# Two-layer network mixing gated recurrence, pooling and latent attention, with normalization

A Trainium2 kernel in Tile, and a series of changes to it. Each change is traced through the code, then its result is given.

Each of the two layers normalizes four chunks of 512 columns, splits them into F16 high and low halves, and multiplies them by split input weights in three passes (`PASSES`). The products feed a gated linear recurrence, a pooling branch and causal attention, whose score blocks pass through `queue` before their value matmuls; `outproj` then adds the scaled output projection to the residual. Side generators held in `side` are advanced by `tick()`, so weight loading, normalization and output projection are issued between the main matmuls. Tiles share tagged slots, such as seven `t` slots in SBUF and one `sm` bank in PSUM, and dependencies follow the order in which the code issues accesses to a tile. The last chunk of the last layer stays in SBUF and is finished in two half-width pieces, while that layer's other chunks reach `final` through `xdr`.

## The inputs

The reference program's inputs, by name, type and shape:

~~~text
x: float32 [1, 2048, 1024]
norm_g: float32 [2, 1024]
w_in: float32 [2, 1024, 2336]
conv_w: float32 [2, 4, 384]
conv_b: float32 [2, 384]
w_rg: float32 [2, 6, 64, 64]
b_rg: float32 [2, 384]
w_ig: float32 [2, 6, 64, 64]
b_ig: float32 [2, 384]
lru_lambda: float32 [2, 384]
q_norm_g: float32 [2, 384]
w_uq: float32 [2, 384, 576]
kv_norm_g: float32 [2, 256]
w_ukv: float32 [2, 256, 768]
w_pool: float32 [2, 4, 64, 64]
pool_scale: float32 [2, 256]
w_out: float32 [2, 1024, 1024]
final_norm_g: float32 [1024]
~~~

## The kernel

This version passes the check below. Parts that the changes do not touch are left out, as marked.

~~~python
import numpy as np
import concourse.bacc as bacc
import concourse.bass as bass
import concourse.tile as tile
from concourse import mybir
from concourse.bass_utils import run_bass_kernel_spmd
F32 = mybir.dt.float32
F32R = mybir.dt.float32r
F16 = mybir.dt.float16
BF16 = mybir.dt.bfloat16
I32 = mybir.dt.int32
AF = mybir.ActivationFunctionType
ALU = mybir.AluOpType
AX = mybir.AxisListType
PSUM = bass.MemoryType.PSUM
DRAM = bass.MemoryType.DRAM
L = 2
D = 1024
S = 2048
C = 512
NC = S // C
KD = D // 128
EPS = 1e-6
LN64 = float(np.log(64.0))
QK_SCALE = float(96.0 ** -0.5)
NZW = 6
LASTC = ((0, 256), (256, 512))
RATES = (6, 5, 4)
WARM = 34
PT = 4
YG = 3
NL = 15
BANKS = {"mm": 3, "ax": 2, "sm": 1, "po": 1, "su": 1}
PAR = {}
NPAR = 0
for _n, _w in (("ng", 16), ("prm", 48), ("kg", 4), ("qg", 6), ("pscl", 4), ("fg", 8), ("rcnt", 34)):
    PAR[_n] = (NPAR, _w)
    NPAR += _w
RUNITS = [((0, c), (1, c)) for c in range(NC)] + [((2, c), (2, c + 1)) for c in range(0, NC, 2)]
MAGIC = float(0x5F3759DF)
def body(nc, tc, a, ctx):
    pool = lambda name, side, **kw: tc.tile_pool(name=name, bufs=1, side=side, reuse_waits="tile", **kw)
    cst = ctx.enter_context(pool("cst", "left"))
    big = ctx.enter_context(pool("big", "left"))
    zwp = ctx.enter_context(pool("zwp", "left"))
    tp = ctx.enter_context(pool("tp", "left"))
    psum = ctx.enter_context(tc.tile_pool(name="psum", bufs=1, space=PSUM))
    dram = ctx.enter_context(tc.tile_pool(name="dram", bufs=1, space=DRAM))
    zwt = [zwp.tile([128, 3 * 2048], F16, name=f"zw{i}") for i in range(2)]
    def T(name):
        return tp.tile([128, 512], F32, tag="t", bufs=7, name=name)
    def PS(tag, name):
        return psum.tile([128, 512], F32, tag=tag, bufs=BANKS[tag], name=name)
    def dbg(key, shape):
        if key in a:
            return a[key]
        return dram.tile(shape, F32, name=key)
    idh = cst.tile([128, 128], F16, name="idh")
    idb = cst.tile([128, 128], BF16, name="idb")
    mkk = cst.tile([128, 128], BF16, name="mkk")
    mkq = cst.tile([128, 512], BF16, name="mkq")
    ones = cst.tile([128, 128], F32, name="ones")
    on16 = cst.tile([128, 32], F16, name="on16")
    junk = cst.tile([128, 512], BF16, name="junk")
    tiny = cst.tile([128, 2], F32, name="tiny")
    gp = cst.tile([128, L, 3, 4], F32, name="gp")
    par = cst.tile([128, NPAR], F32, name="par")
    gs = cst.tile([128, L, KD], F32, name="gs")
    hsc = cst.tile([128, L, 2], F32, name="hsc")
    hinv = cst.tile([128, L], F32, name="hinv")
    gsq = cst.tile([128, L], F32, name="gsq")
    def view(name, *shape):
        o, n = PAR[name]
        v = par[:, o : o + n]
        if len(shape) == 2:
            return v.rearrange("p (a b) -> p a b", a=shape[0])
        if len(shape) == 3:
            return v.rearrange("p (a b c) -> p a b c", a=shape[0], b=shape[1])
        return v
    ng, prm, kg, qg = view("ng", L, KD), view("prm", L, 3, 8), view("kg", L, 2), view("qg", L, 3)
    pscl, fg, rcnt = view("pscl", L, 2), view("fg", KD), view("rcnt", 2, 17)
    nc.vector.memset(ones[:], 1.0)
    nc.vector.memset(on16[:], 1.0)
    nc.vector.memset(tiny[:, 0:1], 1e-30)
    nc.vector.memset(tiny[:, 1:2], LN64)
    nc.vector.memset(mkq[:], 0.0)
    def masks():
        idf = T("idf")
        nc.sync.dma_start(idf[:, 0:384], a["masks"])
        nc.vector.tensor_copy(idh[:], idf[:, 0:128])
        nc.vector.tensor_copy(idb[:], idf[:, 0:128])
        nc.vector.tensor_copy(mkq[:, 384:512], idf[:, 128:256])
        nc.vector.tensor_copy(mkk[:], idf[:, 256:384])
    def gate_params(room):
        o, n = PAR["prm"]
        nc.sync.dma_start(room[:, 0:n], a["par"][:, o : o + n])
        pr = room[:, 0:n].rearrange("p (a b c) -> p a b c", a=L, b=3)
        nc.vector.tensor_scalar(gp[:, :, :, 0:2], pr[:, :, :, 5:7], 0.5, None, ALU.mult)
# ... lines 99 to 101 left out
        nc.scalar.activation(w_, lam, AF.Abs)
        nc.scalar.activation(e_, w_, AF.Exp, scale=-1.0)
        nc.vector.tensor_scalar(q_, e_, 2.0, None, ALU.add)
        nc.vector.reciprocal(q_, q_)
# ... lines 106 to 116 left out
        nc.vector.tensor_scalar(gp[:, :, :, 3:4], m_, 2.0, None, ALU.mult)
    side = []
    clock = [0]
    def step(item):
        try:
            item[0] = clock[0] + max(1, next(item[1]))
        except StopIteration:
            side.remove(item)
    def spawn(gen):
        item = [clock[0], gen]
        side.append(item)
        step(item)
    def tick():
        clock[0] += 1
        for item in list(side):
            if item[0] <= clock[0]:
                step(item)
    def pow2(ss, out):
        hb = tp.tile([128, 2], I32, tag="p2h", bufs=4, name="hb")
        o = out.bitcast(I32)
        if ss.shape[1] > 1:
            nc.vector.tensor_reduce(out[:, 0:1], ss, AX.X, ALU.add)
            ss = out[:, 0:1]
        nc.vector.tensor_scalar(o[:, 0:1], ss.bitcast(I32), 24, None, ALU.logical_shift_right)
        nc.vector.tensor_scalar(hb[:, 0:1], o[:, 0:1], -1.0, 203.0, ALU.mult, ALU.add)
        nc.vector.tensor_scalar(hb[:, 1:2], o[:, 0:1], 51.0, None, ALU.add)
        nc.vector.tensor_scalar(o, hb[:], 23, None, ALU.logical_shift_left)
    def gains():
        ps = PS("sm", "pp")
        for l in range(L):
            nc.scalar.activation(junk[:, 0:KD], ng[:, l, :], AF.Square, accum_out=gsq[:, l : l + 1])
        nc.tensor.matmul(ps[:, 0:L], ones[:], gsq[:], start=True, stop=True)
        for l in range(L):
            pow2(ps[:, l : l + 1], hsc[:, l, :])
            nc.vector.tensor_scalar(gs[:, l, :], ng[:, l, :], hsc[:, l, 0:1], 2.0 ** -4, ALU.mult, ALU.mult)
            nc.vector.tensor_scalar(hinv[:, l : l + 1], hsc[:, l, 1:2], 2.0 ** 4, None, ALU.mult)
    def small(name, n=2, dt=F32, bufs=4):
        return cst.tile([128, n], dt, tag=name, bufs=bufs, name=name)
    def prep(srcs, gains, outs, sc, tag="sm", done=None):
        raws = []
        ssq = tp.tile([128, 8], F32, tag="ssq", bufs=4, name="ssq")
        for src in srcs:
            kp, n = src.shape[1], src.shape[2]
            raw = T("raw")
            r = raw[:, 0 : kp * n].rearrange("p (k n) -> p k n", k=kp)
            nc.sync.dma_start(r, src)
            raws.append((raw, r, kp, n))
        yield 1
        for i, (raw, r, kp, n) in enumerate(raws):
            if gains is not None:
                nc.gpsimd.tensor_tensor(r, r, gains[i].unsqueeze(2).broadcast_to([128, kp, n]), ALU.mult)
            nc.scalar.activation(
                junk[:, 0 : kp * n], raw[:, 0 : kp * n], AF.Square, accum_out=ssq[:, i : i + 1]
            )
        yield 1
        ps = PS(tag, "pp")
        n = len(raws)
        nc.tensor.matmul(ps[:, 0:n], ones[:], ssq[:, 0:n], start=True, stop=True)
        pow2(ps[:, 0:n], sc)
        for (raw, r, kp, n), (hi, lo) in zip(raws, outs):
            nc.scalar.activation(hi, r, AF.Copy, scale=sc[:, 0:1])
            nc.vector.scalar_tensor_tensor(lo, r, sc[:, 0:1], hi, ALU.mult, ALU.subtract)
        if done is not None:
            done()
    def rsqrt_compact(psrc, n, post):
        tr = T("tr")
        w = psrc.shape[1]
        nc.vector.transpose(tr[:, 0:w], psrc)
        v = tp.tile([128, w // 32], F32, tag="rv", bufs=3, name="rv")
        y = tp.tile([128, w // 32], F32, tag="ry", bufs=8, name="ry")
        t = tp.tile([128, w // 32], F32, tag="rt", bufs=3, name="rt")
        nc.vector.tensor_scalar(
            v[:], tr[:, 0:w].rearrange("p (b j) -> p b j", j=32)[:, :, 0], 1.0 / n, EPS, ALU.mult, ALU.add
        )
        nc.vector.tensor_scalar(t[:].bitcast(I32), v[:].bitcast(I32), 1, None, ALU.logical_shift_right)
        nc.vector.tensor_scalar(
            y[:].bitcast(I32), t[:].bitcast(I32), -1.0, MAGIC, ALU.mult, ALU.add
        )
        for i in range(3):
            nc.vector.tensor_tensor(t[:], y[:], y[:], ALU.mult)
            nc.vector.scalar_tensor_tensor(t[:], t[:], -0.5, v[:], ALU.mult, ALU.mult)
            nc.vector.scalar_tensor_tensor(y[:], t[:], 1.5, y[:], ALU.add, ALU.mult)
        if post != 1.0:
            nc.vector.tensor_scalar(y[:], y[:], post, None, ALU.mult)
        return y
    def spread(y, rb):
        nc.vector.transpose(
            rb.rearrange("p (b j) -> p b j", j=32), y[:].unsqueeze(2).broadcast_to([128, y.shape[1], 32])
        )
    ydr = [dbg(f"y{l}", [KD, 128, S]) for l in range(L)]
    sgd = [dbg(f"sg{l}", [3, 128, S]) for l in range(L)]
    krd = [dram.tile([NC, 32, 2, C], F16, name=f"kr{l}") for l in range(L)]
    wodr = [dram.tile([KD, 128, 2, KD, 128], F16, name=f"wo{l}") for l in range(L)]
    xdr = [dbg(f"x{l}", [KD, 128, S]) for l in range(L)]
    PASSES = ((0, 0), (0, 1), (1, 0))
    CS = [slice(c * C, (c + 1) * C) for c in range(NC)]
    swap = [(i + 16) % 32 for i in range(32)]
    def layer_start(l, rinv):
        zt = pool("zt", "right")
        st = {"l": l, "zw": {}, "zt": zt, "zp": zt.__enter__(), "x": a["xT"] if l == 0 else xdr[l - 1]}
        hab = [big.tile([128, 2, KD, S // 2], F16, tag=t, name="h" + t) for t in "AB"]
        st["h"] = lambda i, k, c: hab[c // 2][:, i, k, C * (c % 2) : C * (c % 2) + C]
        def LT(name, dt=F32):
            return st["zp"].tile([128, 528], dt, tag="l", bufs=NL, name=name)
        st["LT"] = LT
        def hstage(c, pace, room=None):
            xs = []
            for k in range(KD):
                xk = LT("xk")[:, 0:C] if room is None else room[k]
                nc.sync.dma_start(xk, st["x"][k, :, CS[c]])
                xs.append(xk)
            if pace and room is None:
                yield 1
            if l == 0:
                na = 1 if c else 2
                accs = [LT("acc")[:, 0:C] for _ in range(na)] if room is None else [room[-1]]
                for k in range(KD):
                    acc = accs[k % na]
                    if k < na:
                        sq = acc
                    elif room is not None:
                        sq = room[KD + k % 5]
                    else:
                        sq = LT("sq")[:, 0:C] if c == 0 else T("sq")[:]
                    nc.scalar.activation(sq, xs[k], AF.Square)
                    if k >= na:
                        nc.vector.tensor_tensor(acc, acc, sq, ALU.add)
                    if pace and k == 3 and c and room is None:
                        yield 1
                ps = PS("sm", "pn")
                for n, acc in enumerate(accs):
                    nc.tensor.matmul(ps[:], ones[:], acc, start=n == 0, stop=n == na - 1)
                y = rsqrt_compact(ps[:], D, 1.0)
            else:
                y = rinv[c]
            rb = LT("rb")[:, 0:C]
            spread(y, rb)
            for k in range(KD):
                eng = nc.vector if k % 2 else nc.gpsimd
                eng.tensor_tensor(xs[k], xs[k], rb, ALU.mult)
                hi, lo, g = st["h"](0, k, c), st["h"](1, k, c), gs[:, l, k : k + 1]
                nc.scalar.activation(hi, xs[k], AF.Copy, scale=g)
                nc.vector.scalar_tensor_tensor(lo, xs[k], g, hi, ALU.mult, ALU.subtract)
                if pace and k % 2:
                    yield 1
        st["hstage"] = hstage
        return st
    ZSETS = ((0, 3, 15, 16, 17), (1, 4, 11, 13), (2, 5, 12, 14), (6, 7), (8, 9, 10))
    ZORDER = tuple(m for z in ZSETS for m in z)
    def zweight(st, m, tag="sm"):
        l = st["l"]
        x = ZORDER.index(m) % NZW
        w = zwt[x // 3][:, 2048 * (x % 3) : 2048 * (x % 3) + 2048].rearrange("p (i k n) -> p i k n", i=2, k=KD)
        sc = small("zsc", 4, bufs=16)
        st["zw"][m] = (w, sc)
        def done():
            nc.vector.tensor_tensor(sc[:, 2:3], sc[:, 1:2], hinv[:, l : l + 1], ALU.mult)
            nc.vector.tensor_scalar(sc[:, 3:4], sc[:, 2:3], 0.5, None, ALU.mult)
        ks = (slice(0, 4), slice(4, 8))
        return prep(
            [a["win"][l, m, :, k, :] for k in ks],
            None,
            [(w[:, 0, k, :], w[:, 1, k, :]) for k in ks],
            sc[:, 0:2],
            done=done,
            tag=tag,
        )
    zbank = [0]
    def zgroup(st, m, c):
        w, sc = st["zw"][m]
        zbank[0] += 1
        ps = PS(("mm", "mm", "po", "mm", "su")[zbank[0] % 5], "zps")
        n = 0
        for k in range(KD):
            for i, j in PASSES:
                nc.tensor.matmul(
                    ps[:], w[:, i, k, :], st["h"](j, k, c), start=n == 0, stop=n == 3 * KD - 1
                )
                n += 1
        return ps, sc
    def layer(st):
        l = st["l"]
        last = l + 1 == L
        LT = st["LT"]
        mlq = pool("mlq", "left")
        mq = mlq.__enter__()
        mlk = pool("mlk", "left")
        mp = mlk.__enter__()
        lsa = mq.tile([128, 11, 528], F32, tag="cqh", name="lsa")
        lsb = mp.tile([128, 7, 528], F32, tag="ckh", name="lsb")
        ssy = cst.tile([128, NC, KD], F32, tag="ssy", bufs=2, name="ssy")
        def emit_y(y, k, c):
            nc.sync.dma_start(ydr[l][k, :, CS[c]], y)
            nc.scalar.activation(junk[:], y, AF.Square, accum_out=ssy[:, c, k : k + 1])
        groups = []
        for z in ZSETS:
            groups += [(m, c) for c in range(NC) for m in z]
            if z == (6, 7):
                groups.append(("kr", 0))
        uses = {m: [g for g, (n, _) in enumerate(groups) if n == m] for m in ZORDER}
        begin = {}
        for p in range(len(ZORDER)):
            m = ZORDER[p]
            if m in st["zw"]:
# ... lines 321 to 324 left out
        def lru_weights():
            for j in range(3):
                gr = T("gr")
                g3 = gr[:, 0:256].rearrange("p (g m) -> p g m", g=2)
                nc.sync.dma_start(g3, a["wg"][l, j])
                gw = mq.tile([128, 2, 2, 128], F32R, tag="wq", bufs=3, name="gw")
                nc.scalar.activation(gw[:, 0], g3, AF.Copy)
                nc.vector.tensor_tensor(gw[:, 1], g3, gw[:, 0].bitcast(F32), ALU.subtract)
                gws.append(gw)
        halo = cst.tile([128, 3, 4], F32, tag="halo", bufs=1, name="halo")
        nc.vector.memset(halo[:], 0.0)
        def scratch(c, n):
            x = 6 * (c % 2) + n
            return lsa[:, x, 0:C] if x < 11 else lsb[:, x - 11, 0:C]
# ... lines 339 to 368 left out
        def lru_out(j, c, ps, sc):
            sg = scratch(c, 5)
            nc.scalar.activation(sg, ps[:], AF.Tanh, scale=sc[:, 3:4])
            nc.vector.scalar_tensor_tensor(sg, sg, 1.0, ps[:], ALU.add, ALU.mult)
            yield YG + 1
            tr, ti, tt, hsn = (scratch(c, n) for n in (1, 2, 3, 4))
            nc.vector.scalar_tensor_tensor(ti, tr, 0.5, ti, ALU.mult, ALU.mult)
            nc.vector.tensor_tensor_scan(hsn, tt, ti, halo[:, j, 3:4], ALU.mult, ALU.add)
            nc.vector.tensor_copy(halo[:, j, 3:4], hsn[:, C - 1 : C])
            nc.vector.scalar_tensor_tensor(sg, sg, sc[:, 3:4], hsn, ALU.mult, ALU.mult)
            emit_y(sg, j, c)
        pws = {}
        H = 15
        def pool_weights(j):
            gr = T("gr")
            nc.sync.dma_start(gr[:, 0:128], a["wp"][l, j])
            pw = LT("pw", F32R)[:, 0:256].rearrange("p (i m) -> p i m", i=2)
            nc.scalar.activation(pw[:, 0], gr[:, 0:128], AF.Copy)
            nc.vector.tensor_tensor(pw[:, 1], gr[:, 0:128], pw[:, 0].bitcast(F32), ALU.subtract)
            prev = tp.tile([128, 16], F32, tag="phalo", bufs=2, name="prev")
            nc.vector.memset(prev[:], 0.0)
            pws[j] = (pw, prev)
# ... lines 391 to 423 left out
        def pool_gate(j, c, ps, sc):
            sg = LT("sg")[:, 0:C]
            nc.scalar.activation(sg, ps[:], AF.Tanh, scale=sc[:, 3:4])
            nc.vector.scalar_tensor_tensor(sg, sg, 1.0, ps[:], ALU.add, ALU.mult)
            yf = small("yf", 1, bufs=4)
            nc.vector.tensor_tensor(yf[:], sc[:, 3:4], pscl[:, l, j : j + 1], ALU.mult)
            pg_[j, c] = (sg, yf, None)
            return
            yield
        hats = {}
        lat = {}
        def latent(kind, i, c, ps, sc):
            n = 2 if kind == "k" else 3
            if kind not in hats:
                nm = "ckh" if kind == "k" else "cqh"
                hats[kind] = (mp if kind == "k" else mq).tile([128, 2, n, S], F16, tag=nm, name=nm)
# ... lines 440 to 464 left out
        wr = mp.tile([128, 2, KD, 32], F16, tag="wr", name="wr")
        krt = mp.tile([128, 2, 512], F16, tag="krt", name="krt")
# ... lines 467 to 493 left out
        wk = mp.tile([128, 2, 2, 384], F16, name="wk")
        wv = mp.tile([128, 2, 2, 384], F16, name="wv")
# ... lines 496 to 516 left out
        def value_weights():
            yield from prep(
                [a["wukv"][l, :, i : i + 1, 384:768] for i in range(2)],
                [kg[:, l, i : i + 1] for i in range(2)],
                [(wv[:, 0, i : i + 1, :], wv[:, 1, i : i + 1, :]) for i in range(2)],
                vsc[:],
            )
            nc.vector.tensor_scalar(gbf[:], gbf[:], 4.0, vsc[:, 1:2], ALU.mult, ALU.mult)
        def query_weights():
            ks = (slice(0, 2), slice(2, 3))
            for _ in range(3):
                wq.append(mq.tile([128, 2, 3, 192], F16, tag="wq", bufs=3, name="wq"))
# ... lines 529 to 537 left out
        def attn_gate(j, c, ps, sc):
            sg = LT("sg")[:, 0:C]
            nc.scalar.activation(sg, ps[:], AF.Tanh, scale=sc[:, 3:4])
            nc.vector.scalar_tensor_tensor(sg, sg, 1.0, ps[:], ALU.add, ALU.mult)
            nc.sync.dma_start(sgd[l][j, :, CS[c]], sg)
            if c == 0:
                nc.vector.tensor_copy(gbf[:, j : j + 1], sc[:, 3:4])
            return
            yield
        kq = []
        def head_tiles(p, where, tag):
            t = where.tile([128, 2, 4, S], F16, tag=tag, name=f"kq{p}")
            kq.append(t)
            nc.gpsimd.memset(t[96:97, :, 0, :], 32768.0)
            for h in range(2):
                for i in range(2):
                    nc.sync.dma_start(
                        t[64:96, h, i, :].rearrange("r (c x) -> r c x", c=NC), krd[l][:, :, i, :].rearrange("c r x -> r c x")
                    )
        def split64(p, i, c, ps, scale):
            t = tp.tile([128, 2, 512], F16, tag="t", bufs=7, name="pq")
            nc.scalar.activation(t[:, 0, :], ps[:], AF.Copy, scale=scale)
            nc.vector.scalar_tensor_tensor(t[:, 1, :], ps[:], scale, t[:, 0, :], ALU.mult, ALU.subtract)
            for h in range(2):
                nc.sync.dma_start(kq[p][0:64, h, i : i + 2, CS[c]], t[64 * h : 64 * h + 64, :, :])
        def keys(p, c, tag):
            ps = PS(tag, "kps")
            for n in range(6):
                k, (i, j) = n // 3, PASSES[n % 3]
                nc.tensor.matmul(
                    ps[:], wk[:, i, k, 128 * p : 128 * p + 128], hats["k"][:, j, k, CS[c]], start=n == 0, stop=n == 5
                )
            split64(p, 0, c, ps, sig[:, 2:3])
# ... lines 571 to 584 left out
        def query(p, c, tag):
            ps = PS(tag, "qps")
            for n in range(9):
                k, (i, j) = n // 3, PASSES[n % 3]
                nc.tensor.matmul(
                    ps[:], wq[p][:, i, k, 0:128], hats["q"][:, j, k, CS[c]], start=n == 0, stop=n == 8
                )
            split64(p, 2, c, ps, 2.0 ** -13)
        def q_rope(x, tag):
# ... lines 594 to 613 left out
            t = tp.tile([128, 2, 512], F16, tag="t", bufs=7, name="pr")
# ... lines 615 to 618 left out
        def queries(c, tags, rtag, ps_=(0, 1, 2)):
            for p in ps_:
                query(p, c, tags[p % len(tags)])
                yield 1
            q_rope(c, rtag)
            yield 1
            if c % 2 == 0:
                q_rope(NC + c // 2, rtag)
                yield 1
        def early():
            for t in range(6):
                values_of(t, "ax")
                yield 1
            head_tiles(0, big, "A")
            for c in range(NC):
                keys(0, c, "ax")
                yield 1
            for c in range(2):
                query(0, c, "ax")
                yield 1
        wosc = []
        def out_prep():
            ks = (slice(0, 4), slice(4, 8))
            for n in range(KD):
                sc = small("wosc", 2, bufs=8)
                parts = [tp.tile([128, 2, 4, 128], F16, tag="t", bufs=7, name="wp") for _ in ks]
                yield from prep(
                    [a["wout"][l, n, :, k, :] for k in ks], None, [(w[:, 0], w[:, 1]) for w in parts], sc[:]
                )
                for k, w in zip(ks, parts):
                    nc.sync.dma_start(wodr[l][n][:, :, k, :], w[:])
                wosc.append(sc)
                yield 3
# ... lines 652 to 699 left out
        def bank():
            turn[0] += 1
            return ("mm", "po", "mm", "su", "mm")[turn[0] % 5]
# ... lines 703 to 712 left out
        def row_max(qc, p, per):
            t = kq[p]
            mx = tp.tile([128, 8, 4], F32, tag="mx", bufs=2, name="mx")
# ... lines 716 to 733 left out
            nm = tp.tile([128, 8], F16, tag="nm", bufs=2, name="nm")
            if qc:
                m8 = tp.tile([128, 8], F32, tag="m8", bufs=2, name="m8")
# ... lines 737 to 752 left out
        def maxima(n, per):
            while maxed[0] < n:
                yield from row_max(*units[maxed[0]], per)
                maxed[0] += 1
# ... lines 757 to 766 left out
        pp = ppo.__enter__()
        wo, ap_ = {}, []
        def out_weights():
            for n in range(KD):
                w = ap_[0].tile([128, 2, KD, 128], F16, tag="wo", bufs=8, name="wo")
                nc.sync.dma_start(w[:], wodr[l][n])
                wo[n] = (w, wosc[n])
                yield 2
        ready = {}
        def finish(qc, p, po, su):
            o = T("o")
            nc.scalar.copy(o[:], po[:])
            tr = T("tr")
            nc.vector.transpose(tr[:], su[:])
            sg = T("sg")
            nc.sync.dma_start(sg[:], sgd[l][p, :, CS[qc]])
            v = tp.tile([128, 16], F32, tag="rv", bufs=3, name="rv")
            w = tp.tile([128, 16], F32, tag="rt", bufs=3, name="rw")
            nc.vector.tensor_copy(v[:], tr[:].rearrange("p (b j) -> p b j", j=32)[:, :, 0])
            for g in range(4):
                s_ = 32 * (g ^ 1)
                nc.vector.tensor_copy(w[32 * g : 32 * g + 32, :], v[s_ : s_ + 32, :])
            nc.vector.tensor_tensor(v[:], v[:], w[:], ALU.add)
            nc.vector.reciprocal(v[:], v[:])
            rb = tr[:]
            spread(v, rb)
            yield 1
            nc.vector.tensor_tensor(o[:], o[:], rb, ALU.mult)
            nc.vector.scalar_tensor_tensor(o[:], o[:], gbf[:, p : p + 1], sg[:], ALU.mult, ALU.mult)
            emit_y(o[:], 3 + p, qc)
            ready[qc] = ready.get(qc, 0) + 1
        def scores(qc, p, kb, acc):
            t = kq[p]
            o = max(0, kb - 4 * qc) * 128
            qs = slice(qc * C + o, qc * C + C)
            ks = slice(kb * 128, kb * 128 + 128)
            diag = kb >= 4 * qc
            first, end = kb == 0, kb == 4 * qc + 3
            pw_ = pp.tile([128, 2, 512], F32, tag="p32", bufs=3, name="p32")
            ph = pw_[:].bitcast(BF16).rearrange("p h (n e) -> p h n e", e=2)[:, :, :, 1]
            pl = pp.tile([128, 2, 512], F16, tag="pl", bufs=2, name="pl")
            for h in range(2):
                ps = PS("mm", "sps")
                nc.tensor.matmul(ps[:, o:C], t[0:97, h, 0, ks], t[0:97, h, 2, qs], start=True, stop=False)
                nc.tensor.matmul(ps[:, o:C], t[0:96, h, 0, ks], t[0:96, h, 3, qs], start=False, stop=False)
                nc.tensor.matmul(ps[:, o:C], t[0:96, h, 1, ks], t[0:96, h, 2, qs], start=False, stop=not diag)
                if diag:
                    nc.tensor.matmul(ps[:, o : o + 128], idb[:], mkk[:], start=False, stop=True)
                nc.scalar.activation(pw_[:, h, o:C], ps[:, o:C], AF.Exp, scale=sig[:, 4:5], bias=tiny[:, 1:2])
            nc.vector.tensor_tensor(pl[:, :, o:C], pw_[:, :, o:C], ph[:, :, o:C], ALU.subtract)
            parts = (ph, pl)
            def values():
                if first:
                    acc.append(PS("po", "po"))
                    acc.append(PS("su", "su"))
                po, su = acc
                for n, (i, j) in enumerate(PASSES):
                    for h in range(2):
                        nc.tensor.matmul(
                            po[64 * h : 64 * h + 64, o:C],
                            vt[kb // 8][:, kb % 8, 384 * i + 128 * p + 64 * h : 384 * i + 128 * p + 64 * h + 64],
                            parts[j][:, h, o:C],
                            start=first and n == 0,
                            stop=end and n == 2,
                            tile_position=(0, 64 * h),
                        )
                for g in range(4):
                    nc.tensor.matmul(
                        su[32 * g : 32 * g + 32, o:C], on16[:], parts[g % 2][:, g // 2, o:C], start=first, stop=end,
                        tile_position=(0, 32 * g),
                    )
                if end:
                    spawn(finish(qc, p, po, su))
            return values
        rinv = [None] * NC
        hurry = []
        def outproj(c, rate, tags, yb, keep=None):
            ysc = small("ysc", 2, bufs=2)
            ps = PS("ax", "pp")
            nc.tensor.matmul(ps[:, 0:KD], ones[:], ssy[:, c, :], start=True, stop=True)
            pow2(ps[:, 0:KD], ysc[:])
            for k in range(0, KD, 2):
                yr = [T("yr"), T("yr")]
                for e in range(2):
                    nc.sync.dma_start(yr[e][:], ydr[l][k + e, :, CS[c]])
                yield 1
                for e in range(2):
                    nc.scalar.activation(yb[:, 0, k + e, :], yr[e][:], AF.Copy, scale=ysc[:, 0:1])
                    nc.vector.scalar_tensor_tensor(
                        yb[:, 1, k + e, :], yr[e][:], ysc[:, 0:1], yb[:, 0, k + e, :], ALU.mult, ALU.subtract
                    )
            while c and rinv[c - 1] is None:
                yield 1
            if keep is not None:
                yield from outproj_last(c, rate, yb, ysc, keep)
                return
            acc = tp.tile([128, 512], F32, tag="acc", bufs=1, name="acc")
            q = 0
            for n in range(KD):
                while n not in wo:
                    yield 1
                w, sc = wo[n]
                f = small("of", 1, bufs=4)
                nc.vector.tensor_tensor(f[:], sc[:, 1:2], ysc[:, 1:2], ALU.mult)
                ps = PS("mm" if hurry else tags[n % len(tags)], "ops")
                for m in range(3 * KD):
                    k, (i, j) = m // 3, PASSES[m % 3]
                    nc.tensor.matmul(
                        ps[:], w[:, i, k, :], yb[:, j, k, :], start=m == 0, stop=m == 3 * KD - 1
                    )
                    q += 1
                    if not hurry and q % rate == 0:
                        yield 1
                xr = T("xr")
                nc.sync.dma_start(xr[:], xsrc[n, :, CS[c]])
                nc.vector.scalar_tensor_tensor(xr[:], ps[:], f[:, 0:1], xr[:], ALU.mult, ALU.add)
                nc.sync.dma_start(xdr[l][n, :, CS[c]], xr[:])
                if n == 0:
                    nc.scalar.activation(acc[:], xr[:], AF.Square)
                else:
                    sq = T("sq")
                    nc.scalar.activation(sq[:], xr[:], AF.Square)
                    nc.vector.tensor_tensor(acc[:], acc[:], sq[:], ALU.add)
            yield 1
            ps = PS("ax", "pn")
            nc.tensor.matmul(ps[:], ones[:], acc[:], start=True, stop=True)
            rinv[c] = rsqrt_compact(ps[:], D, 1.0)
        def outproj_last(c, rate, yb, ysc, keep):
            xf, fs = [], small("ol", KD, bufs=1)
            for n in range(KD):
                xf.append(keep())
                nc.sync.dma_start(xf[n][:], xsrc[n, :, CS[c]])
                while n not in wo:
                    yield 1
                nc.vector.tensor_tensor(fs[:, n : n + 1], wo[n][1][:, 1:2], ysc[:, 1:2], ALU.mult)
            q = 0
            for lo, hi in LASTC:
                s, g = slice(lo, hi), slice(c * C + lo, c * C + hi)
                acc = tp.tile([128, 512], F32, tag="acc", bufs=1, name="acc")
                for n in range(KD):
                    ps = PS("mm", "ops")
                    for m in range(3 * KD):
                        k, (i, j) = m // 3, PASSES[m % 3]
                        nc.tensor.matmul(
                            ps[:, s], wo[n][0][:, i, k, :], yb[:, j, k, s],
                            start=m == 0, stop=m == 3 * KD - 1,
                        )
                        q += 1
                        if not hurry and q % rate == 0:
                            yield 1
                    x = xf[n][:, s]
                    nc.vector.scalar_tensor_tensor(x, ps[:, s], fs[:, n : n + 1], x, ALU.mult, ALU.add)
                    if n == 0:
                        nc.scalar.activation(acc[:, s], x, AF.Square)
                    else:
                        sq = T("sq")
                        nc.scalar.activation(sq[:, s], x, AF.Square)
                        if n < KD - 1:
                            nc.vector.tensor_tensor(acc[:, s], acc[:, s], sq[:, s], ALU.add)
                    nc.scalar.activation(x, x, AF.Copy, scale=fg[:, n : n + 1])
                ps = PS("ax", "pn")
                nc.tensor.matmul(ps[:, s], ones[:], acc[:, s], start=True, stop=False)
                nc.tensor.matmul(ps[:, s], ones[:], sq[:, s], start=False, stop=True)
                y = rsqrt_compact(ps[:, s], D, 1.0)
                rb = T("rb")
                spread(y, rb[:, s])
                for n in range(KD):
                    x = xf[n][:, s]
                    nc.vector.tensor_tensor(x, x, rb[:, s], ALU.mult)
                    nc.sync.dma_start(a["out"][n, :, g], x)
        def final(c):
            rb = T("rb")[:]
            spread(rinv[c], rb)
            for k in range(KD):
                xk = T("xk")
                nc.sync.dma_start(xk[:], xdr[l][k, :, CS[c]])
                yield 1 if c == NC - 2 else 3
                nc.vector.scalar_tensor_tensor(xk[:], xk[:], fg[:, k : k + 1], rb, ALU.mult, ALU.mult)
                nc.sync.dma_start(a["out"][k, :, CS[c]], xk[:])
        xsrc = st["x"]
        fp_, kept_ = [], []
        def keep():
            kept_.append(fp_[0].tile([128, 512], F32, tag="x", bufs=8, name="xf"))
            return kept_[-1]
        def out_stream():
            for c in range(NC - 1):
                while ready.get(c, 0) < 3:
                    yield 1
                yb = ap_[0].tile([128, 2, KD, C], F16, tag="yb", bufs=1, name="yb")
                yield from outproj(c, RATES[c], ("sm",), yb)
                if last:
                    yield 1
                    spawn(final(c))
        def later_queries():
            for c in range(2, NC):
                yield from queries(c, ("sm",), "sm")
        while maxed[0] < 3:
            tick()
        lq = later_queries()
        spawn(lq)
        spawn(maxima(len(units), 2))
        queue = []
        for u, (qc, p) in enumerate(units):
            nk = 4 * qc + 4
            acc = []
            while maxed[0] <= u:
                tick()
            if u == 3:
                for _ in lq:
                    pass
                mlq.__exit__(None, None, None)
                att = pool("att", "left")
                ap_.append(att.__enter__())
                spawn(out_weights())
                spawn(out_stream())
            for kb in range(nk):
                queue.append(scores(qc, p, kb, acc))
                if len(queue) > 2:
                    queue.pop(0)()
                tick()
        for v in queue:
            v()
            tick()
        while ready.get(NC - 1, 0) < 3:
            tick()
        yb3 = big.tile([128, 2, KD, C], F16, tag="B", name="yb3")
        pre = outproj(NC - 1, 24, ("mm",), yb3, keep if last else None)
        ppo.__exit__(None, None, None)
        kqr.__exit__(None, None, None)
        if last:
            fin = pool("fin", "right")
            fp_.append(fin.__enter__())
        spawn(pre)
        for _ in range(PT):
            tick()
        hurry.append(True)
        tick()
        hurry.clear()
        nst = None
        if not last:
            nst = layer_start(l + 1, rinv)
            for m in ZORDER[:NZW]:
                nst["zw"][m] = None
            def starts():
                yield 2
                yield from nst["hstage"](0, True)
                yield from nst["hstage"](1, True)
            def weights(ms):
                for m in ms:
                    yield from zweight(nst, m, "ax")
            spawn(starts())
            spawn(weights(ZORDER[:NZW]))
            while side:
                tick()
        else:
            while side:
                tick()
            fin.__exit__(None, None, None)
        att.__exit__(None, None, None)
        return nst
    nc.sync.dma_start(par[:], a["par"])
    gains()
    warm = PS("su", "warm")
    for _ in range(WARM):
        nc.tensor.matmul(warm[:], mkq[:, 0:128], mkq[:], start=True, stop=True)
    st = layer_start(0, None)
    first = [zweight(st, m) for m in ZORDER[:NZW]]
    spawn(st["hstage"](0, True))
    spawn(first[0])
    tick()
    tick()
    tick()
    for g in first[1:]:
        spawn(g)
        tick()
    gate_params(st["LT"]("sp"))
    masks()
    while side:
        tick()
    for l in range(L):
        st = layer(st)
def arrange(x, norm_g, w_in, conv_w, conv_b, w_rg, b_rg, w_ig, b_ig, lru_lambda,
            q_norm_g, w_uq, kv_norm_g, w_ukv, w_pool, pool_scale, w_out, final_norm_g):
    f = np.float32
    A = lambda v: np.ascontiguousarray(np.asarray(v))
# ... lines 1052 to 1054 left out
    starts = [0, 128, 256, 384, 512, 640, 1152, 1280, 768, 896, 1024, 1824, 1952, 2080, 2208, 1440, 1568, 1696]
    wk_ = w_in.reshape(L, KD, 128, w_in.shape[2]).transpose(0, 2, 1, 3)
    ins["win"] = A(np.stack([wk_[:, :, :, s : s + 128] for s in starts], axis=1))
    ins["wkr"] = A(wk_[:, :, :, 1408:1440])
# ... lines 1059 to 1099 left out
    two = lambda t, c: np.tile(t[:, C * c : C * c + C], (2, 1))
# ... lines 1101 to 1114 left out
def launch(nc, ins, outs):
    from contextlib import ExitStack
    a = {}
    for k, v in ins.items():
        a[k] = nc.dram_tensor(k, v.shape, F32, kind="ExternalInput").ap()
    for k, s in outs.items():
        a[k] = nc.dram_tensor(k, s, F32, kind="ExternalOutput").ap()
    with tile.TileContext(nc) as tc, ExitStack() as ctx:
        body(nc, tc, a, ctx)
    if not nc.is_finalized():
        nc.finalize()
def kernel(**arrays):
    ins = arrange(**arrays)
    nc = bacc.Bacc("TRN2", target_bir_lowering=False, num_devices=1)
    launch(nc, ins, {"out": [KD, 128, S]})
    r = run_bass_kernel_spmd(nc, [ins], core_ids=[0])
    out = r.results[0]["out"]
    return np.ascontiguousarray(out.reshape(D, S).T)[None]
~~~

## The check

Each version is built for the chip and then run in the instruction-level simulator with its race detector on. The run must end, and the outputs must be finite and agree with the reference within bounds. A version can fail by a data race (a PSUM bank conflict among them), a semaphore race, a deadlock, NaN or inf, wrong values, a read of memory that it has not written, or a refusal by the build. The simulator fills memory that was never written with NaN and refuses most reads of bytes that still belong to an earlier tile. Tile gives a tile its slot at its first write; tiles of one tag take their slots in the order in which the code first writes them, while other ready work may be reordered; a deadlock over slots is found when the kernel is built.

## Change 1, to the kernel above

~~~diff
--- before.py
+++ after.py
@@ -24,7 +24,6 @@
 LN64 = float(np.log(64.0))
 QK_SCALE = float(96.0 ** -0.5)
 NZW = 6
-LASTC = ((0, 256), (256, 512))
 RATES = (6, 5, 4)
 WARM = 34
 PT = 4
@@ -180,13 +179,12 @@
             done()
     def rsqrt_compact(psrc, n, post):
         tr = T("tr")
-        w = psrc.shape[1]
-        nc.vector.transpose(tr[:, 0:w], psrc)
-        v = tp.tile([128, w // 32], F32, tag="rv", bufs=3, name="rv")
-        y = tp.tile([128, w // 32], F32, tag="ry", bufs=8, name="ry")
-        t = tp.tile([128, w // 32], F32, tag="rt", bufs=3, name="rt")
+        nc.vector.transpose(tr[:], psrc)
+        v = tp.tile([128, 16], F32, tag="rv", bufs=3, name="rv")
+        y = tp.tile([128, 16], F32, tag="ry", bufs=8, name="ry")
+        t = tp.tile([128, 16], F32, tag="rt", bufs=3, name="rt")
         nc.vector.tensor_scalar(
-            v[:], tr[:, 0:w].rearrange("p (b j) -> p b j", j=32)[:, :, 0], 1.0 / n, EPS, ALU.mult, ALU.add
+            v[:], tr[:].rearrange("p (b j) -> p b j", j=32)[:, :, 0], 1.0 / n, EPS, ALU.mult, ALU.add
         )
         nc.vector.tensor_scalar(t[:].bitcast(I32), v[:].bitcast(I32), 1, None, ALU.logical_shift_right)
         nc.vector.tensor_scalar(
@@ -201,7 +199,7 @@
         return y
     def spread(y, rb):
         nc.vector.transpose(
-            rb.rearrange("p (b j) -> p b j", j=32), y[:].unsqueeze(2).broadcast_to([128, y.shape[1], 32])
+            rb.rearrange("p (b j) -> p b j", j=32), y[:].unsqueeze(2).broadcast_to([128, 16, 32])
         )
     ydr = [dbg(f"y{l}", [KD, 128, S]) for l in range(L)]
     sgd = [dbg(f"sg{l}", [3, 128, S]) for l in range(L)]
@@ -857,9 +855,6 @@
                     )
             while c and rinv[c - 1] is None:
                 yield 1
-            if keep is not None:
-                yield from outproj_last(c, rate, yb, ysc, keep)
-                return
             acc = tp.tile([128, 512], F32, tag="acc", bufs=1, name="acc")
             q = 0
             for n in range(KD):
@@ -877,10 +872,11 @@
                     q += 1
                     if not hurry and q % rate == 0:
                         yield 1
-                xr = T("xr")
+                xr = T("xr") if keep is None else keep()
                 nc.sync.dma_start(xr[:], xsrc[n, :, CS[c]])
                 nc.vector.scalar_tensor_tensor(xr[:], ps[:], f[:, 0:1], xr[:], ALU.mult, ALU.add)
-                nc.sync.dma_start(xdr[l][n, :, CS[c]], xr[:])
+                if keep is None:
+                    nc.sync.dma_start(xdr[l][n, :, CS[c]], xr[:])
                 if n == 0:
                     nc.scalar.activation(acc[:], xr[:], AF.Square)
                 else:
@@ -891,56 +887,16 @@
             ps = PS("ax", "pn")
             nc.tensor.matmul(ps[:], ones[:], acc[:], start=True, stop=True)
             rinv[c] = rsqrt_compact(ps[:], D, 1.0)
-        def outproj_last(c, rate, yb, ysc, keep):
-            xf, fs = [], small("ol", KD, bufs=1)
-            for n in range(KD):
-                xf.append(keep())
-                nc.sync.dma_start(xf[n][:], xsrc[n, :, CS[c]])
-                while n not in wo:
-                    yield 1
-                nc.vector.tensor_tensor(fs[:, n : n + 1], wo[n][1][:, 1:2], ysc[:, 1:2], ALU.mult)
-            q = 0
-            for lo, hi in LASTC:
-                s, g = slice(lo, hi), slice(c * C + lo, c * C + hi)
-                acc = tp.tile([128, 512], F32, tag="acc", bufs=1, name="acc")
-                for n in range(KD):
-                    ps = PS("mm", "ops")
-                    for m in range(3 * KD):
-                        k, (i, j) = m // 3, PASSES[m % 3]
-                        nc.tensor.matmul(
-                            ps[:, s], wo[n][0][:, i, k, :], yb[:, j, k, s],
-                            start=m == 0, stop=m == 3 * KD - 1,
-                        )
-                        q += 1
-                        if not hurry and q % rate == 0:
-                            yield 1
-                    x = xf[n][:, s]
-                    nc.vector.scalar_tensor_tensor(x, ps[:, s], fs[:, n : n + 1], x, ALU.mult, ALU.add)
-                    if n == 0:
-                        nc.scalar.activation(acc[:, s], x, AF.Square)
-                    else:
-                        sq = T("sq")
-                        nc.scalar.activation(sq[:, s], x, AF.Square)
-                        if n < KD - 1:
-                            nc.vector.tensor_tensor(acc[:, s], acc[:, s], sq[:, s], ALU.add)
-                    nc.scalar.activation(x, x, AF.Copy, scale=fg[:, n : n + 1])
-                ps = PS("ax", "pn")
-                nc.tensor.matmul(ps[:, s], ones[:], acc[:, s], start=True, stop=False)
-                nc.tensor.matmul(ps[:, s], ones[:], sq[:, s], start=False, stop=True)
-                y = rsqrt_compact(ps[:, s], D, 1.0)
-                rb = T("rb")
-                spread(y, rb[:, s])
-                for n in range(KD):
-                    x = xf[n][:, s]
-                    nc.vector.tensor_tensor(x, x, rb[:, s], ALU.mult)
-                    nc.sync.dma_start(a["out"][n, :, g], x)
-        def final(c):
+        def final(c, kept=None):
             rb = T("rb")[:]
             spread(rinv[c], rb)
             for k in range(KD):
-                xk = T("xk")
-                nc.sync.dma_start(xk[:], xdr[l][k, :, CS[c]])
-                yield 1 if c == NC - 2 else 3
+                if kept is None:
+                    xk = T("xk")
+                    nc.sync.dma_start(xk[:], xdr[l][k, :, CS[c]])
+                    yield 3
+                else:
+                    xk = kept[k]
                 nc.vector.scalar_tensor_tensor(xk[:], xk[:], fg[:, k : k + 1], rb, ALU.mult, ALU.mult)
                 nc.sync.dma_start(a["out"][k, :, CS[c]], xk[:])
         xsrc = st["x"]
@@ -1019,6 +975,9 @@
             while side:
                 tick()
         else:
+            while side:
+                tick()
+            spawn(final(NC - 1, kept_))
             while side:
                 tick()
             fin.__exit__(None, None, None)
~~~

The change removes `outproj_last`, sends the last layer's final chunk through the common `outproj` loop into tiles from `keep`, finishes it with `final(NC - 1, kept_)`, and fixes `rsqrt_compact` and `spread` at full width. Two things are to be checked: whether the eight `kept_` tiles hold the residual rows until `final` stores them, and whether every `psrc` and `y` reaching `rsqrt_compact` and `spread` is full width.

`fin` gives tag `x` `bufs=8`, and `keep()` is called once for each `n` in `range(KD)`: eight tiles, eight slots, no reuse. A sync load fills `xr`, the vector engine adds the projection in place, and the Square only reads it. The first `while side: tick()` runs `pre` to its end, so `kept_` has eight entries and `rinv[NC - 1]` is set before `spawn(final(NC - 1, kept_))`. With `kept` given, `final` reaches no yield; all eight products and stores are issued in one step, and `fin.__exit__` comes after them. Chunks 0 to 2 pass no `keep`, so `xdr` is written before `final(c)` loads it.

The half-width call, `rsqrt_compact(ps[:, s], D, 1.0)` with 256 columns, leaves with `outproj_last`, as does the loop over `LASTC`. The printed callers that remain, in `hstage` and `outproj`, pass `ps[:]` of 512 columns, and 512 / 32 = 16. In the printed code `spread` receives such a `y`, or the [128, 16] `v` of `finish`, with an `rb` of 512 columns each time.

Verdict: it passes the check.

Result: the version passed the check.

## Change 2, on top of change 1

~~~diff
--- before.py
+++ after.py
@@ -24,9 +24,8 @@
 LN64 = float(np.log(64.0))
 QK_SCALE = float(96.0 ** -0.5)
 NZW = 6
-RATES = (6, 5, 4)
+RATE = 6
 WARM = 34
-PT = 4
 YG = 3
 NL = 15
 BANKS = {"mm": 3, "ax": 2, "sm": 1, "po": 1, "su": 1}
@@ -800,9 +799,7 @@
             ks = slice(kb * 128, kb * 128 + 128)
             diag = kb >= 4 * qc
             first, end = kb == 0, kb == 4 * qc + 3
-            pw_ = pp.tile([128, 2, 512], F32, tag="p32", bufs=3, name="p32")
-            ph = pw_[:].bitcast(BF16).rearrange("p h (n e) -> p h n e", e=2)[:, :, :, 1]
-            pl = pp.tile([128, 2, 512], F16, tag="pl", bufs=2, name="pl")
+            parts = []
             for h in range(2):
                 ps = PS("mm", "sps")
                 nc.tensor.matmul(ps[:, o:C], t[0:97, h, 0, ks], t[0:97, h, 2, qs], start=True, stop=False)
@@ -810,9 +807,12 @@
                 nc.tensor.matmul(ps[:, o:C], t[0:96, h, 1, ks], t[0:96, h, 2, qs], start=False, stop=not diag)
                 if diag:
                     nc.tensor.matmul(ps[:, o : o + 128], idb[:], mkk[:], start=False, stop=True)
-                nc.scalar.activation(pw_[:, h, o:C], ps[:, o:C], AF.Exp, scale=sig[:, 4:5], bias=tiny[:, 1:2])
-            nc.vector.tensor_tensor(pl[:, :, o:C], pw_[:, :, o:C], ph[:, :, o:C], ALU.subtract)
-            parts = (ph, pl)
+                pw_ = pp.tile([128, 512], F32, tag="p32", bufs=6, name="p32")
+                ph = pw_[:].bitcast(BF16).rearrange("p (n e) -> p n e", e=2)[:, :, 1]
+                pl = pp.tile([128, 512], F16, tag="pl", bufs=4, name="pl")
+                nc.scalar.activation(pw_[:, o:C], ps[:, o:C], AF.Exp, scale=sig[:, 4:5], bias=tiny[:, 1:2])
+                nc.vector.tensor_tensor(pl[:, o:C], pw_[:, o:C], ph[:, o:C], ALU.subtract)
+                parts.append((ph, pl))
             def values():
                 if first:
                     acc.append(PS("po", "po"))
@@ -823,14 +823,14 @@
                         nc.tensor.matmul(
                             po[64 * h : 64 * h + 64, o:C],
                             vt[kb // 8][:, kb % 8, 384 * i + 128 * p + 64 * h : 384 * i + 128 * p + 64 * h + 64],
-                            parts[j][:, h, o:C],
+                            parts[h][j][:, o:C],
                             start=first and n == 0,
                             stop=end and n == 2,
                             tile_position=(0, 64 * h),
                         )
                 for g in range(4):
                     nc.tensor.matmul(
-                        su[32 * g : 32 * g + 32, o:C], on16[:], parts[g % 2][:, g // 2, o:C], start=first, stop=end,
+                        su[32 * g : 32 * g + 32, o:C], on16[:], parts[g // 2][g % 2][:, o:C], start=first, stop=end,
                         tile_position=(0, 32 * g),
                     )
                 if end:
@@ -870,7 +870,7 @@
                         ps[:], w[:, i, k, :], yb[:, j, k, :], start=m == 0, stop=m == 3 * KD - 1
                     )
                     q += 1
-                    if not hurry and q % rate == 0:
+                    if q % rate == 0:
                         yield 1
                 xr = T("xr") if keep is None else keep()
                 nc.sync.dma_start(xr[:], xsrc[n, :, CS[c]])
@@ -894,7 +894,7 @@
                 if kept is None:
                     xk = T("xk")
                     nc.sync.dma_start(xk[:], xdr[l][k, :, CS[c]])
-                    yield 3
+                    yield 1
                 else:
                     xk = kept[k]
                 nc.vector.scalar_tensor_tensor(xk[:], xk[:], fg[:, k : k + 1], rb, ALU.mult, ALU.mult)
@@ -909,10 +909,10 @@
                 while ready.get(c, 0) < 3:
                     yield 1
                 yb = ap_[0].tile([128, 2, KD, C], F16, tag="yb", bufs=1, name="yb")
-                yield from outproj(c, RATES[c], ("sm",), yb)
+                yield from outproj(c, RATE, ("sm",), yb)
                 if last:
                     yield 1
-                    spawn(final(c))
+                    yield from final(c)
         def later_queries():
             for c in range(2, NC):
                 yield from queries(c, ("sm",), "sm")
@@ -949,15 +949,6 @@
         pre = outproj(NC - 1, 24, ("mm",), yb3, keep if last else None)
         ppo.__exit__(None, None, None)
         kqr.__exit__(None, None, None)
-        if last:
-            fin = pool("fin", "right")
-            fp_.append(fin.__enter__())
-        spawn(pre)
-        for _ in range(PT):
-            tick()
-        hurry.append(True)
-        tick()
-        hurry.clear()
         nst = None
         if not last:
             nst = layer_start(l + 1, rinv)
@@ -970,11 +961,15 @@
             def weights(ms):
                 for m in ms:
                     yield from zweight(nst, m, "ax")
+            spawn(pre)
             spawn(starts())
             spawn(weights(ZORDER[:NZW]))
             while side:
                 tick()
         else:
+            fin = pool("fin", "right")
+            fp_.append(fin.__enter__())
+            spawn(pre)
             while side:
                 tick()
             spawn(final(NC - 1, kept_))
~~~

The change splits the `scores` tiles per head, uses one `RATE`, runs `final` inside `out_stream`, and spawns `pre` without its head start, after `layer_start` or `fin`. Two things are to be checked: whether the `p32` and `pl` slots cover the blocks pending in `queue`, and whether `pre`, `starts` and `weights` can take their `t`, `ax` and `B` slots in the order written.

`queue.pop(0)()` runs after the append once three blocks are queued, so three blocks are open: 3 × 2 = 6 `p32` tiles for `bufs=6`, and six `pl` tiles for `bufs=4`. The fifth `pl` write waits for the oldest block's `values`. Those matmuls read that block's written tiles beside `vt` and `on16`, and a new unit's `po` and `su` are freed by the `finish` already spawned, so they can run ahead and release the slot. Bytes per partition stay at 12 KiB and 4 KiB, and `parts[h][j]` selects the former head and half.

In layer 0 `starts` runs layer 1's `hstage`, which skips `if l == 0` and takes neither `t` nor `ax`. Its `rinv[0]` and `rinv[1]` come from two `outproj` runs of 4 + 32 + 1 = 37 ticks each, while the score blocks of chunks 1 to 3 give 24 + 36 + 48 = 108 ticks. `weights` keeps two `raw` tiles, `pre` two `yr`, and a running `outproj` two more: six of seven. Every `ax` tile is written and read within one step. `B` is taken at the first write: `hstage(0)` and `hstage(1)` write only `hA`, so `yb3` precedes `hB`. In the last layer `fp_` is filled before `spawn(pre)`, and `pre` waits for `rinv[c - 1]`.

Verdict: it passes the check.

Result: the version passed the check.

## Change 3, on top of change 2

~~~diff
--- before.py
+++ after.py
@@ -25,7 +25,7 @@
 QK_SCALE = float(96.0 ** -0.5)
 NZW = 6
 RATE = 6
-WARM = 34
+WARM = 28
 YG = 3
 NL = 15
 BANKS = {"mm": 3, "ax": 2, "sm": 1, "po": 1, "su": 1}
@@ -150,7 +150,7 @@
             nc.vector.tensor_scalar(hinv[:, l : l + 1], hsc[:, l, 1:2], 2.0 ** 4, None, ALU.mult)
     def small(name, n=2, dt=F32, bufs=4):
         return cst.tile([128, n], dt, tag=name, bufs=bufs, name=name)
-    def prep(srcs, gains, outs, sc, tag="sm", done=None):
+    def prep(srcs, gains, outs, sc, tag="sm", done=None, wait=1):
         raws = []
         ssq = tp.tile([128, 8], F32, tag="ssq", bufs=4, name="ssq")
         for src in srcs:
@@ -159,7 +159,7 @@
             r = raw[:, 0 : kp * n].rearrange("p (k n) -> p k n", k=kp)
             nc.sync.dma_start(r, src)
             raws.append((raw, r, kp, n))
-        yield 1
+        yield wait
         for i, (raw, r, kp, n) in enumerate(raws):
             if gains is not None:
                 nc.gpsimd.tensor_tensor(r, r, gains[i].unsqueeze(2).broadcast_to([128, kp, n]), ALU.mult)
@@ -260,7 +260,7 @@
         return st
     ZSETS = ((0, 3, 15, 16, 17), (1, 4, 11, 13), (2, 5, 12, 14), (6, 7), (8, 9, 10))
     ZORDER = tuple(m for z in ZSETS for m in z)
-    def zweight(st, m, tag="sm"):
+    def zweight(st, m, wait=1):
         l = st["l"]
         x = ZORDER.index(m) % NZW
         w = zwt[x // 3][:, 2048 * (x % 3) : 2048 * (x % 3) + 2048].rearrange("p (i k n) -> p i k n", i=2, k=KD)
@@ -276,7 +276,7 @@
             [(w[:, 0, k, :], w[:, 1, k, :]) for k in ks],
             sc[:, 0:2],
             done=done,
-            tag=tag,
+            wait=wait,
         )
     zbank = [0]
     def zgroup(st, m, c):
@@ -837,7 +837,6 @@
                     spawn(finish(qc, p, po, su))
             return values
         rinv = [None] * NC
-        hurry = []
         def outproj(c, rate, tags, yb, keep=None):
             ysc = small("ysc", 2, bufs=2)
             ps = PS("ax", "pp")
@@ -863,7 +862,7 @@
                 w, sc = wo[n]
                 f = small("of", 1, bufs=4)
                 nc.vector.tensor_tensor(f[:], sc[:, 1:2], ysc[:, 1:2], ALU.mult)
-                ps = PS("mm" if hurry else tags[n % len(tags)], "ops")
+                ps = PS(tags[n % len(tags)], "ops")
                 for m in range(3 * KD):
                     k, (i, j) = m // 3, PASSES[m % 3]
                     nc.tensor.matmul(
@@ -960,7 +959,7 @@
                 yield from nst["hstage"](1, True)
             def weights(ms):
                 for m in ms:
-                    yield from zweight(nst, m, "ax")
+                    yield from zweight(nst, m)
             spawn(pre)
             spawn(starts())
             spawn(weights(ZORDER[:NZW]))
~~~

The change replaces `zweight`'s `tag` with `wait`, so the next layer's weight sums use the `sm` bank instead of `ax`, removes `hurry`, and shortens the warm-up. Two things are to be checked: whether `prep` and `outproj` can share the one `sm` slot without a circular wait through the `t` slots, and whether every remaining call of `zweight` fits its new third parameter.

`sm` is one bank. In the draining loop `pre` uses `("mm",)`, so only an `outproj` still running in `out_stream` competes with `prep`. It opens `ops` with its first matmul, yields after 6, 12, 18 and 24 matmuls, and reads `ops` into `xr` in its fifth step. `weights` stands later in `side`, so four of its steps fall between. A `prep` advances in two steps, so two `pp` tiles queue behind `ops` and a third pair of loads is issued: 3 × 2 = 6 `raw` tiles held. `xr` takes the seventh `t` slot, its update reads `ops` and frees `sm`, each `pp` follows, and `pow2` needs no `t` slot. The `yr` tiles of `pre` wait for `ysc`, from `ax`, not for `sm`, and free themselves. No circle forms.

The printed calls are `zweight(st, m)` and `zweight(nst, m)`, with two arguments, so `wait` is 1 and `yield wait` equals the old `yield 1`. The printed code no longer reads `hurry`. `WARM` only counts matmuls with `start=True` that overwrite `warm`.

Verdict: it passes the check.

Result: the version passed the check.

## Change 4, to the kernel above

~~~diff
--- before.py
+++ after.py
@@ -857,9 +857,6 @@
                     )
             while c and rinv[c - 1] is None:
                 yield 1
-            if keep is not None:
-                yield from outproj_last(c, rate, yb, ysc, keep)
-                return
             acc = tp.tile([128, 512], F32, tag="acc", bufs=1, name="acc")
             q = 0
             for n in range(KD):
~~~

The change deletes the branch in `outproj` that handed the last layer's final chunk to `outproj_last`, so that chunk continues through the common loop. Two things are to be checked: whether the columns `CS[NC - 1]` of `a["out"]` are still written by some path, and whether the pool `fin` can be opened and closed when `keep` is not called.

The last layer's final chunk is `outproj(NC - 1, 24, ("mm",), yb3, keep)`. Without the branch, `keep` is never consulted: each `xr` is a `T` tile, the loop stores it by `nc.sync.dma_start(xdr[l][n, :, CS[c]], xr[:])`, and `rinv[c]` is set after the loop. In the printed code `a["out"]` is written in two functions. `outproj_last` now has no caller. `final` is spawned only by `out_stream`, whose `for c in range(NC - 1)` covers chunks 0, 1 and 2. `CS[3]` is columns 1536 to 2047, so for all eight `k` these columns receive no store. The simulator leaves never-written memory as NaN, and `kernel` transposes it into sequence rows 1536 onward. On a chip these rows would equally lack the result, which stays in `xdr[1]`, unscaled by `rinv[3]` and `fg`.

`fin` is still opened after `ppo` and `kqr` are closed, and closed before `att`. `keep` is not called, so `kept_` stays empty and the pool owns no tile whose release anything awaits. The pool is harmless; the missing store alone decides, and the output is not finite.

Verdict: it produces NaN or inf.

Result: the version produced NaN or inf.

~~~text
output 0 (1, 2048, 1024): relative error nan (under 2e-2 is asked for); farthest at (0, 1536, 0): nan for 2.2363030910491943; 524288 of 2097152 elements are not finite
~~~

## Change 5, on top of change 2

~~~diff
--- before.py
+++ after.py
@@ -25,7 +25,7 @@
 QK_SCALE = float(96.0 ** -0.5)
 NZW = 6
 RATE = 6
-WARM = 34
+WARM = 28
 YG = 3
 NL = 15
 BANKS = {"mm": 3, "ax": 2, "sm": 1, "po": 1, "su": 1}
@@ -150,7 +150,7 @@
             nc.vector.tensor_scalar(hinv[:, l : l + 1], hsc[:, l, 1:2], 2.0 ** 4, None, ALU.mult)
     def small(name, n=2, dt=F32, bufs=4):
         return cst.tile([128, n], dt, tag=name, bufs=bufs, name=name)
-    def prep(srcs, gains, outs, sc, tag="sm", done=None):
+    def prep(srcs, gains, outs, sc, tag="sm", done=None, wait=1):
         raws = []
         ssq = tp.tile([128, 8], F32, tag="ssq", bufs=4, name="ssq")
         for src in srcs:
@@ -159,7 +159,7 @@
             r = raw[:, 0 : kp * n].rearrange("p (k n) -> p k n", k=kp)
             nc.sync.dma_start(r, src)
             raws.append((raw, r, kp, n))
-        yield 1
+        yield wait
         for i, (raw, r, kp, n) in enumerate(raws):
             if gains is not None:
                 nc.gpsimd.tensor_tensor(r, r, gains[i].unsqueeze(2).broadcast_to([128, kp, n]), ALU.mult)
@@ -260,7 +260,7 @@
         return st
     ZSETS = ((0, 3, 15, 16, 17), (1, 4, 11, 13), (2, 5, 12, 14), (6, 7), (8, 9, 10))
     ZORDER = tuple(m for z in ZSETS for m in z)
-    def zweight(st, m, tag="sm"):
+    def zweight(st, m, wait=1):
         l = st["l"]
         x = ZORDER.index(m) % NZW
         w = zwt[x // 3][:, 2048 * (x % 3) : 2048 * (x % 3) + 2048].rearrange("p (i k n) -> p i k n", i=2, k=KD)
@@ -276,7 +276,7 @@
             [(w[:, 0, k, :], w[:, 1, k, :]) for k in ks],
             sc[:, 0:2],
             done=done,
-            tag=tag,
+            wait=wait,
         )
     zbank = [0]
     def zgroup(st, m, c):
@@ -960,7 +960,7 @@
                 yield from nst["hstage"](1, True)
             def weights(ms):
                 for m in ms:
-                    yield from zweight(nst, m, "ax")
+                    yield from zweight(nst, m)
             spawn(pre)
             spawn(starts())
             spawn(weights(ZORDER[:NZW]))
~~~

The change gives `prep` and `zweight` a `wait` parameter, drops `zweight`'s `tag` so the next layer's weight sums go to `sm` rather than `ax`, and lowers `WARM`. Two things are to be checked: whether all callers of `zweight` pass a third argument usable as a tick count, and whether `raw` and `xr` tiles can all get `t` slots while `outproj` holds `sm`.

The printed calls are `zweight(st, m)` in `first` and `zweight(nst, m)` in `weights`. Neither passes a third argument, so `wait` is 1, and `step` computes `max(1, next(item[1]))` from an integer as it did with `yield 1`. `prep` then falls back on `tag="sm"`, the bank `first` used already. `hurry` stays an empty list that nothing fills, so `outproj` always picks from `tags`.

`outproj` can hold `sm` only from `out_stream`, since `pre` has `("mm",)`. With `RATE` 6 the 24 matmuls of one `ops` tile spread over four steps, and `xr` comes in the fifth. `weights` is stepped after `out_stream` in each tick, so it gets four steps in that span. Every second step queues a `pp` and loads two new `raw` tiles, so two finished pairs and one new pair can be stuck: six `t` slots. `pre`'s `yr` tiles depend on `ax`, not on `sm`, and drain. The seventh slot goes to `xr`; its update releases `ops`, the waiting `pp` tiles run in turn, and the `raw` tiles are freed. `sq` then finds a slot.

Verdict: it passes the check.

Result: the version passed the check.

## Change 6, on top of change 1

~~~diff
--- before.py
+++ after.py
@@ -891,12 +891,9 @@
             rb = T("rb")[:]
             spread(rinv[c], rb)
             for k in range(KD):
-                if kept is None:
-                    xk = T("xk")
-                    nc.sync.dma_start(xk[:], xdr[l][k, :, CS[c]])
-                    yield 3
-                else:
-                    xk = kept[k]
+                xk = T("xk")
+                nc.sync.dma_start(xk[:], xdr[l][k, :, CS[c]])
+                yield 1 if c == NC - 2 else 3
                 nc.vector.scalar_tensor_tensor(xk[:], xk[:], fg[:, k : k + 1], rb, ALU.mult, ALU.mult)
                 nc.sync.dma_start(a["out"][k, :, CS[c]], xk[:])
         xsrc = st["x"]
~~~

The change makes `final` load every chunk from `xdr` into a `T` tile, whatever `kept` holds, and shortens the yield for chunk `NC - 2`. Two things are to be checked: whether the `t` slots suffice for the `xk` tiles beside those of `outproj` at the new pace, and whether `xdr[l]` has been written for every chunk that `final` loads.

For chunks 0 and 1 `final` still yields 3 for each row block, and for chunk 2 it now yields 1. At either pace it holds `rb` and one `xk`, because each `xk` is read and stored before the next is taken. Beside it stand two `yr` tiles or one short-lived pair from `outproj`, and the three tiles of a `finish`: 2 + 2 + 3 = 7 of the printed tiles at once. By the time `pre` adds its pair, no `finish` is left. For chunk 3 `side` is empty before the spawn, so `final` is alone. The slots suffice.

`xdr[l]` has one writer, `nc.sync.dma_start(xdr[l][n, :, CS[c]], xr[:])`, under `if keep is None:`. Chunks 0 to 2 pass no `keep` and are written. In the last layer chunk 3 passes `keep`, so its eight row blocks stay in the `kept_` tiles and the store is skipped. `spawn(final(NC - 1, kept_))` no longer looks at `kept`: its first load, `k` = 0, takes 128 by 512 elements at `CS[3]` of `xdr[1]`, bytes that nothing wrote. The simulator holds NaN there, and a chip would return whatever that DRAM contained.

Verdict: it produces NaN or inf.

Result: the version produced NaN or inf.

~~~text
NonfiniteError: x1_102 has 65536 nan elements, 100%
~~~
